# A change to a kernel

A Trainium2 kernel in Tile. Each change is traced through the code before it is run; then its result is given, and at the end why.

## The inputs

From the reference program:

~~~python
D_MODEL = 1024
BATCH = 1
SEQ = 512
DEPTH = 1
DEC_BATCH = 1
DEC_SEQ = 32
PAST_LEN = 1024
CHUNK = 64
Q_BLOCK = 128
DIFF_HEADS = 4
HEAD_DIM = 64
DIFF_WIDTH = DIFF_HEADS * 2 * HEAD_DIM
GMLP_GROUPS = 4
GMLP_CHUNK = 128
GMLP_GROUP_DIM = 128
GMLP_WIDTH = GMLP_GROUPS * GMLP_GROUP_DIM
MIX_WIDTH = DIFF_WIDTH + GMLP_WIDTH
IN_COLS = 3 * DIFF_WIDTH + 2 * GMLP_WIDTH
D_FF = 2816
N_MEM = 256
MEM_HEADS = 4
MEM_HEAD_DIM = D_MODEL // MEM_HEADS
LN_EPS = 1e-5
ALPHA = (2 * DEPTH) ** 0.25
BETA = (8 * DEPTH) ** -0.25
kernel_name = "hybrid_diffattn_gmlp_macaron_deepnorm_stream_step"
F32 = jnp.float32
_first_inputs = setup_inputs
_narrow_inputs = setup_inputs
~~~

The reference program's inputs, by name, type and shape:

~~~text
x_prompt: float32 [1, 512, 1024]
x_sample: float32 [1, 32, 1024]
cache_k: float32 [1, 1, 1024, 4, 2, 64]
cache_v: float32 [1, 1, 1024, 4, 128]
cache_mem_k: float32 [1, 1, 256, 4, 256]
cache_mem_v: float32 [1, 1, 256, 4, 256]
mem_prompt: float32 [1, 256, 1024]
ffn1_w_gu: float32 [1, 1024, 5632]
ffn1_w_down: float32 [1, 2816, 1024]
ln1_g: float32 [1, 1024]
ln1_b: float32 [1, 1024]
w_in: float32 [1, 1024, 2560]
lambda_q1: float32 [1, 64]
lambda_k1: float32 [1, 64]
lambda_q2: float32 [1, 64]
lambda_k2: float32 [1, 64]
subln_g: float32 [1, 128]
gmlp_ln_g: float32 [1, 512]
gmlp_ln_b: float32 [1, 512]
gmlp_ws: float32 [1, 4, 128, 128]
gmlp_bs: float32 [1, 4, 128]
w_out: float32 [1, 1024, 1024]
ln2_g: float32 [1, 1024]
ln2_b: float32 [1, 1024]
cross_wq: float32 [1, 1024, 1024]
cross_wk: float32 [1, 1024, 1024]
cross_wv: float32 [1, 1024, 1024]
cross_wo: float32 [1, 1024, 1024]
ln3_g: float32 [1, 1024]
ln3_b: float32 [1, 1024]
ffn2_w_gu: float32 [1, 1024, 5632]
ffn2_w_down: float32 [1, 2816, 1024]
ln4_g: float32 [1, 1024]
ln4_b: float32 [1, 1024]
~~~

## The kernel

This version passes the check below. Parts that the changes do not touch are left out, as marked.

~~~python
import itertools
import math
from contextlib import ExitStack
import concourse.bass as bass
import concourse.tile as tile
from concourse import mybir
from concourse.masks import make_identity
from concourse._compat import with_exitstack
F32 = mybir.dt.float32
F32R = mybir.dt.float32r
I32 = mybir.dt.int32
AF = mybir.ActivationFunctionType
ALU = mybir.AluOpType
AX = mybir.AxisListType
P = 128
D_MODEL = 1024
NK = 8
NP_TOK = 512
NS_TOK = 32
T = NP_TOK + NS_TOK
HALF = 272
HALVES = ((0, HALF), (HALF, T))
TOK_TILES = ((0, 128), (128, 128), (256, 128), (384, 128), (512, 32))
PIECES = {
    "ffn1": ((0, 6), (6, 14), (14, 22)),
    "ffn2": ((0, 2), (2, 8), (8, 14), (14, 22)),
}
HEADS = 4
HD = 64
PAST = 1024
NMEM = 256
ALPHA = 2.0 ** 0.25
LAM_INIT = 0.2
F32_MAX = 3.4e38
EPS = 1e-5
SLOPES = [2.0 ** (-2 * (h + 1)) for h in range(HEADS)]
CH = 1024
FIRST = 512
SEVEN = {"ffn1": range(2, 22), "ffn2": range(4, 22)}
SEVEN_DOWN = {"ffn1": (), "ffn2": ((2, 8), (8, 14))}
POOL_LN = (7,)
POOL_LAST = (6, 7)
POOL_W = {
    "ck": (1, 2),
    "cmk": (1,),
    "cmv": (0, 1),
    "cv": (3,),
    "gv": (0, 1),
    "k": (0, 3),
    "q": (1, 2, 3),
    "u": (1, 2, 3),
    "v": (0,),
    "wk": (1, 4, 5, 7),
    "wo": (0, 1, 4, 5, 6, 7),
    "wout": (1, 2, 5),
    "wq": (1, 4, 5, 7),
    "wv": (0, 1, 2, 3, 4, 6, 7),
}
POOL_W = [(k, i) for k, l in POOL_W.items() for i in l] + ["k", "mv", "v"]
GM_TAG = "scp"
SAMPLE_TAGS = ('pt', 'scp', 'acc', 'po')
ATT_TAG = "pt"
WOUT_K = (1, 4, 5, 7, 6, 0, 3, 2)
MID_ORDER = (
    "a0 a0 a0 a0 a0 a1 a0 a1 q2 a0 a0 a1 a0 a1 a1 a0 k2 a1 s0 a1 a1 a1 v1 a2 a1 q3 k3 a2 a2 a2 u1 a2 a2 "
    "a2 a2 w0 a3 a3 a2 a3 g1 x1 a3 a2 a3 a3 a3 n u0 a3 a3 s1 x0 u2 u3 m1 m3 m0 a3 m4 w1 x3 m2 y2 y1 x2 y0 "
    "y3"
).split()
MID_WEIGHTS = {"v1": (("v", 2), ("v", 3)), "g1": (("gv", 2), ("gv", 3))}
for _i in range(2):
# ... lines 71 to 76 left out
CROSS_ORDER = (
# ... lines 78 to 80 left out
CROSS_WEIGHTS = {"t": (("cmk", 0), ("cmk", 1)), "p": (("cmv", 0), ("cmv", 1))}
# ... lines 82 to 86 left out
def ffn_steps(tag):
    steps, m = [], 0
    for lo, hi in PIECES[tag]:
        while m < hi:
            n = 4 if tag == "ffn2" and m == 0 else 1
            steps.append((range(m, m + n),))
            m += n
        steps.append((lo, hi))
        if (lo, hi) in SEVEN_DOWN[tag]:
            steps.insert(-1, (range(m, m + 1),))
            m += 1
    return steps
def stream_order():
    order = []
    def folded(entries):
        order.extend(entries + entries[:4])
    def ffn(tag):
        for step in ffn_steps(tag):
            if len(step) == 1:
                gu = [(tag + s, m) for m in step[0] for s in "gu"]
                if len(step[0]) > 1:
                    folded(gu)
                else:
                    order.extend(gu)
            else:
                down = [(tag + "d", *step, m) for m in range(NK)]
                if step == PIECES[tag][-1]:
                    folded(down)
                else:
                    order.extend(down)
    ffn("ffn1")
    first = [("q", 0), ("k", 0), ("q", 1), ("k", 1)]
    order.extend(first + [("v", 0), ("v", 1), ("gv", 0), ("gv", 1)] + first)
    for step in MID_ORDER:
        order.extend(MID_WEIGHTS.get(step, ()))
    folded([("wout", m) for m in range(NK)])
    order.extend(("mem", i) for i in range(2))
    for step in CROSS_ORDER:
        order.extend(CROSS_WEIGHTS.get(step, ()))
    folded([("wo", m) for m in range(NK)])
    ffn("ffn2")
    return order
def by_seven(e):
    if e[0].endswith("d"):
        return e[1:3] in SEVEN_DOWN[e[0][:4]]
    return e[0][:4] in SEVEN and e[0][4:] in ("g", "u") and e[1] in SEVEN[e[0][:4]]
def second_of_seven(e):
    return by_seven(e) and (e[3] % 2 == 1 if e[0].endswith("d") else e[0][4] == "u")
def stream_size(e):
    return (e[2] - e[1]) * P if e[0].endswith("d") else CH
@with_exitstack
def layer_kernel(ctx, tc, d):
    nc = tc.nc
    V, S, G, PE, DMA = nc.vector, nc.scalar, nc.gpsimd, nc.tensor, nc.sync
    cnt = [0]
    def nm(s):
        cnt[0] += 1
        return f"{s}_{cnt[0]}"
    gp = ctx.enter_context(tc.tile_pool(name="gp", bufs=1))
    wp = ctx.enter_context(tc.tile_pool(name="wp", bufs=1))
    acc_pool = ctx.enter_context(tc.tile_pool(name="accp", bufs=2, space=bass.MemoryType.PSUM))
    aux_pool = ctx.enter_context(tc.tile_pool(name="auxp", bufs=2, space=bass.MemoryType.PSUM))
    def acc():
        return acc_pool.tile([P, 2, 512], F32, tag="acc", name=nm("acc"))
    def aux(tag):
        return aux_pool.tile([P, 512], F32, tag=tag, name=nm(tag), bufs=1)
    def scp():
        return aux_pool.tile([P, 512], F32, tag="scp", name=nm("scp"))
    def t1(dt=F32):
        return gp.tile([P, HALF], dt, tag="t1", name=nm("t1"), bufs=3)
    def lnt(tag, bufs, dt=F32):
        return gp.tile([P, HALF], dt, tag=tag, name=nm(tag), bufs=bufs)
    def tiny(w=8, dt=F32, tag="tiny"):
        return gp.tile([P, w], dt, tag=tag, name=nm(tag), bufs=16)
    order = stream_order()
    offs, o = {}, 0
    for e in order:
        if e not in offs:
            offs[e] = o
            o += P * stream_size(e)
    raws, split = {}, {}
    state = {"raw": 0, "split": 0, "next": 0}
    def pool_if(key):
        return G if key in POOL_W else V
    def copy_if(key, out, in_):
        if key in POOL_W:
            S.activation(out, in_, AF.Copy)
        else:
            V.tensor_copy(out, in_)
    def on_pool(i):
        return order[i] in POOL_W
    def parts(i, n):
        return [slice(0, FIRST), slice(FIRST, n)] if i == 0 else [slice(0, n)]
    def emit_raw(upto):
        while state["raw"] < min(upto, len(order)):
# ... lines 182 to 184 left out
            if second_of_seven(order[i]):
                raws[i] = load_sums(i, src)
                state["raw"] += 1
                continue
            t = wp.tile([P, CH], F32, tag="raw", name=nm("raw"), bufs=3)
            for c in parts(i, n):
                state["dma"] = DMA.dma_start(out=t[:, c], in_=src[:, c])
                if i == 0 and c.start == 0:
                    DMA.dma_start(out=D[0], in_=d["xT"][0])
            raws[i] = t
            state["raw"] += 1
    def split_w(src, n, eng):
        hi = wp.tile([P, CH], F32R, tag="whi", name=nm("whi"), bufs=4)
        lo = wp.tile([P, CH], F32R, tag="wlo", name=nm("wlo"), bufs=4)
        S.activation(hi[:, :n], src, AF.Copy)
        eng.tensor_tensor(out=lo[:, :n], in0=src, in1=hi[:, :n].bitcast(F32), op=ALU.subtract)
        return hi, lo
    def load_sums(i, up):
        fp = state["fp"]
        n = stream_size(order[i])
        gate = d["ws"][offs[order[i - 1]] : offs[order[i - 1]] + P * n].rearrange("(p n) -> p n", p=P)
        b0, b1 = slice(0, n // 2), slice(n // 2, n)
        s31 = fp.tile([P, CH], F32, tag="s31", name=nm("s31"), bufs=2)[:, :n]
        a22 = fp.tile([P, CH], F32, tag="a22", name=nm("a22"), bufs=1)[:, :n]
        DMA.dma_start(out=s31[:, b0], in_=gate[:, b0])
        DMA.dma_start(out=s31[:, b1], in_=up[:, b0])
        G.dma_start(out=s31, in_=up, accum_op=ALU.add)
        state["dma"] = DMA.dma_start(out=a22[:, b0], in_=up[:, b1])
        return s31, a22
    class Seven:
        def __init__(self, g, u):
            (self.s31, self.a22), self.w, self.done = u, {}, set()
            self.n = self.a22.shape[1] // 2
            self.g = g[:, : 2 * self.n]
        def step(self, f):
# ... lines 220 to 224 left out
            if f == "sums":
                turn(V.tensor_tensor(out=s2, in0=self.s31[:, n:], in1=self.g[:, :n], op=ALU.add))
                return
            src, names = {
# ... lines 229 to 233 left out
            if f == "D":
                hi, lo = (fp.tile([P, FIRST], F32R, tag=t, name=nm(t), bufs=1)[:, :n] for t in ("whi4", "wlo4"))
            else:
                hi, lo = (wp.tile([P, CH], F32R, tag=t, name=nm(t), bufs=4)[:, : 2 * n] for t in ("whi", "wlo"))
            turn(S.activation(hi, src, AF.Copy))
            turn(V.tensor_tensor(out=lo, in0=src, in1=hi.bitcast(F32), op=ALU.subtract))
            for j, b in enumerate(names):
                c = slice(j * n, (j + 1) * n)
# ... lines 242 to 244 left out
        def all(self):
            for f in ("sums", "A", "B", "C"):
                self.step(f)
            return self
    turns = {}
    def turn(ins, last=None):
        e = ins.ins.engine
        if not state.get("turns"):
            return ins
        if e in turns:
            tc.add_manual_dep(
                ins.ins, turns[e].ins.name,
                mybir.DependencyInfo(mybir.DependencyClass.NoSync, mybir.DependencyReason.DATA), reason="turn",
            )
        turns[e] = last or ins
        return ins
    def emit_split(upto):
        while state["split"] < min(upto, len(order)):
# ... lines 263 to 273 left out
            else:
                hi = wp.tile([P, CH], F32R, tag="whi", name=nm("whi"), bufs=4)
                lo = wp.tile([P, CH], F32R, tag="wlo", name=nm("wlo"), bufs=4)
# ... lines 277 to 284 left out
    def chunks(key, n=1, ahead=1):
        i = state["next"]
        assert order[i][0] == key, (order[i], key)
        state["next"] = i + n
        emit_raw(i + n + 2)
        emit_split(i + n + ahead)
        return [split.pop(j) for j in range(i, i + n)]
    def seven():
        i = state["next"]
        assert by_seven(order[i]) and by_seven(order[i + 1])
        state["next"] = i + 2
        emit_raw(i + 4)
        emit_split(i + 3)
        return split.pop(i).all(), split.get(i + 2)
    def mm3(ps, cols, wh, wl, xh, xl, first, last):
        for p_, (a, b) in zip(ps, cols):
            PE.matmul(p_, lhsT=wh, rhs=xh[:, a:b], start=first, stop=False)
        for p_, (a, b) in zip(ps, cols):
            PE.matmul(p_, lhsT=wh, rhs=xl[:, a:b], start=False, stop=False)
        for p_, (a, b) in zip(ps, cols):
            PE.matmul(p_, lhsT=wl, rhs=xh[:, a:b], start=False, stop=last)
    def proj(ps, cols, ch, xh, xl, nk, ko=None):
        wh, wl = ch
        for i, k in enumerate(ko or range(nk)):
            ks = slice(k * P, (k + 1) * P)
            mm3(ps, cols, wh[:, ks], wl[:, ks], xh[k], xl[k], i == 0, i == nk - 1)
    def const(shape, dt=F32, name=None):
        return gp.tile(shape, dt, name=nm(name or "const"))
    lnp = const([P, 64], name="lnp")
    XH = [gp.tile([P, T], F32R, name=nm("xh")) for _ in range(NK)]
    XL = [gp.tile([P, T], F32R, name=nm("xl")) for _ in range(NK)]
    D = [gp.tile([P, T], F32, name=nm("res")) for _ in range(NK)]
    def split_x(k):
        S.activation(XH[k], D[k], AF.Copy)
        V.tensor_tensor(out=XL[k], in0=D[k], in1=XH[k].bitcast(F32), op=ALU.subtract)
    emit_raw(1)
    for k in range(1, NK):
# ... lines 322 to 335 left out
    gains = lnp.rearrange("p (l s k) -> p l s k", s=2, k=NK)[:, :, 0]
    V.tensor_scalar(out=gains, in0=gains, scalar1=-0.5, scalar2=None, op0=ALU.mult)
    def rsqrt_cols(v, n, tag, w=P, inf=False):
        nv, y, t = tiny(tag=tag), tiny(8, I32, tag), tiny(tag=tag)
        if inf:
            finite = tiny(tag=tag)
            V.tensor_scalar(out=finite[:w, :n], in0=v[:w, :n], scalar1=F32_MAX, scalar2=None, op0=ALU.is_le)
            V.tensor_scalar(out=v[:w, :n], in0=v[:w, :n], scalar1=F32_MAX, scalar2=None, op0=ALU.min)
        V.tensor_scalar(out=nv[:w, :n], in0=v[:w, :n], scalar1=-0.5, scalar2=None, op0=ALU.mult)
        V.tensor_scalar(
            out=y[:w, :n], in0=v[:w, :n].bitcast(I32), scalar1=-0.5, scalar2=1597463007.0,
# ... lines 347 to 360 left out
    class PostNorm:
        def __init__(self, idx, order, alpha=1.0, last=False):
            self.idx, self.order, self.alpha, self.last = idx, order, alpha, last
            self.shift, self.s, self.q = {}, {}, {}
            self.prev, self.count = {}, [0, 0]
        def add(self, m, hf, ps):
# ... lines 367 to 395 left out
            if i == 0:
                self.prev[hf] = (dm, sq)
            elif i == NK - 1 and hf == 1:
                with tc.high_priority(offset=300):
                    PE.matmul(self.m, lhsT=ones1024, rhs=dm, start=False, stop=True)
                    PE.matmul(self.v, lhsT=ones1024, rhs=sq, start=False, stop=True)
            else:
                if i == 1:
                    self.s[hf], self.q[hf] = lnt("hp", 6), lnt("hp", 6)
                    s0, q0 = self.prev.pop(hf)
                else:
                    s0, q0 = self.s[hf], self.q[hf]
# ... lines 408 to 414 left out
        def finish(self, hf):
            a, b = HALVES[hf]
            on_pool = () if hf == 0 else POOL_LAST if self.last else POOL_LN
            mine = [m for m in self.order[hf] if m not in on_pool]
            early = mine[: 2 + hf]
            latest = []
            m2, f, r, ms = (lnt("ln", 4) for _ in range(4))
            def centre(m, eng=V, mean=self.m):
                dm = D[m][:, a:b]
                eng.tensor_tensor(out=dm, in0=dm, in1=mean, op=ALU.subtract)
# ... lines 425 to 439 left out
            def tile_out(m):
# ... lines 441 to 443 left out
                if m in on_pool:
# ... lines 445 to 448 left out
                    else:
                        S.activation(XH[m][:, a:b], dm, AF.Identity, scale=gc, bias=bc)
                        G.tensor_scalar(out=dm, in0=dm, scalar1=gc, scalar2=bc, op0=ALU.mult, op1=ALU.add)
                        G.tensor_tensor(
                            out=XL[m][:, a:b], in0=dm, in1=XH[m][:, a:b].bitcast(F32), op=ALU.subtract
                        )
                else:
                    with ExitStack() as es:
                        if hf == 1 and latest:
                            es.enter_context(tc.issue_after(latest.pop().ins))
                        if m not in early:
                            centre(m)
                        latest.append(
                            V.scalar_tensor_tensor(out=dm, in0=dm, scalar=gc, in1=f, op0=ALU.mult, op1=ALU.mult)
                        )
                    if self.last and hf == 1 and m == mine[-1]:
                        V.tensor_scalar(out=dm, in0=dm, scalar1=bc, scalar2=None, op0=ALU.add)
                    elif self.last:
                        S.activation(dm, dm, AF.Identity, bias=bc)
                    else:
                        S.activation(XH[m][:, a:b], dm, AF.Identity, bias=bc)
                        V.scalar_tensor_tensor(
                            out=XL[m][:, a:b], in0=dm, scalar=bc, in1=XH[m][:, a:b].bitcast(F32),
                            op0=ALU.add, op1=ALU.subtract,
                        )
# ... lines 474 to 479 left out
            def tile_after(m):
                with tc.issue_after(i_f.ins):
                    tile_out(m)
                if m == self.order[hf][-1]:
                    for dm, bc in biases:
                        G.tensor_scalar(out=dm, in0=dm, scalar1=bc, scalar2=None, op0=ALU.add)
            return [lambda m=m: tile_after(m) for m in self.order[hf]]
    FOLDED = [(0, 0), (0, 1), (1, 1), (1, 0)]
    FOLDED_ORDER = [[4 * g + j for f, g in FOLDED if f == hf for j in range(4)] for hf in range(2)]
    def folded(keys):
        held = {}
        for hf, g in FOLDED:
            for j in range(4):
                m = 4 * g + j
                if (hf, g) != (1, 1):
                    held[m] = chunks(keys[m])[0]
                yield m, hf, held.pop(m) if hf else held[m]
            if (hf, g) == (0, 0):
                held.clear()
    def proj_into_norm(key, xh, xl, nk, ln, ko=None):
        todo, share = [], 0
        for i, (m, hf, ch) in enumerate(folded([key] * NK)):
            if i % 2 == 0:
                ps = acc()
            proj([ps[:, i % 2, :HALF]], [HALVES[hf]], ch, xh, xl, nk, ko)
            issued = ln.add(m, hf, ps[:, i % 2, :HALF])
            if ln.count[hf] == NK:
                todo = ln.finish(hf)
                share = -(-NK // (2 * NK - 1 - i)) if hf == 0 else NK
            with ExitStack() as es:
                if hf == 1:
                    for ins in issued:
                        es.enter_context(tc.issue_after(ins.ins))
                for f in todo[:share]:
                    f()
            todo = todo[share:]
    def both(ch, xh, xl, nk):
        ps = acc()
        proj([ps[:, 0, :HALF], ps[:, 1, :HALF]], HALVES, ch, xh, xl, nk)
        return ps[:, :, :HALF]
    def v3(t_):
        return t_.rearrange("p (h n) -> p h n", n=HALF)
    def ffn(tag, ln, split_start, meanwhile=None):
        with tc.tile_pool(name=nm("ffn"), bufs=1) as fp:
            pieces, seven_down = PIECES[tag], SEVEN_DOWN[tag]
            H_bufs = 23 if seven_down else 16
            ft_bufs = 4 if seven_down else 2
            state["fp"] = fp
            def htile():
                return fp.tile([P, T], F32R, tag="H", name=nm("H"), bufs=H_bufs)
            def ftile(dt=F32):
                return fp.tile([P, T], dt, tag="ft", name=nm("ft"), bufs=ft_bufs)
            def split_h(hi, lo, src):
                turn(S.activation(hi, src, AF.Copy))
                turn(V.tensor_tensor(out=lo, in0=src, in1=hi.bitcast(F32), op=ALU.subtract))
            class Whole:
                def __init__(self):
                    self.hi, self.lo = htile(), htile()
                def begin(self):
                    self.f = ftile()
                    return self.f
                def part(self, cs):
                    split_h(self.hi[:, cs], self.lo[:, cs], self.f[:, cs])
                def steps(self):
                    return [lambda: self.part(slice(0, T))]
            class Pair:
                def block(self, f):
                    if f == "b11":
                        return self.e[:, h0], self.e[:, h1]
                    ts, cs = {
                        "b21": (self.o, h0), "b22": (self.o, h1),
                        "t1": (self.t13, h0), "t3": (self.t13, h1), "t4": (self.t42, h0), "t2": (self.t42, h1),
                    }[f]
                    return [t_[:, cs] for t_ in ts]
                def first(self):
                    self.e = htile()
                    split_h(self.e[:, h0], self.e[:, h1], self.fe[:, h0])
                    turn(
                        V.scalar_tensor_tensor(
                            out=self.fe[:, h0], in0=self.fe[:, h0], scalar=-1.0, in1=self.fe[:, h1],
                            op0=ALU.mult, op1=ALU.subtract,
                        )
                    )
                def o_split(self):
                    self.o, self.t42, self.t13 = ((htile(), htile()) for _ in range(3))
                    split_h(*self.o, self.fo)
                def t3(self):
                    turn(V.tensor_tensor(out=self.fe[:, h1], in0=self.fo[:, h1], in1=self.fe[:, h1], op=ALU.subtract))
                def t2_t4(self):
                    fe, fo = self.fe, self.fo
                    turn(
                        V.scalar_tensor_tensor(
                            out=fo[:, h1], in0=fe[:, h0], scalar=-1.0, in1=fo[:, h1], op0=ALU.mult, op1=ALU.subtract
                        )
                    )
                    turn(V.tensor_tensor(out=fo[:, h0], in0=fo[:, h0], in1=fo[:, h1], op=ALU.subtract))
                def t42_split(self):
                    split_h(*self.t42, self.fo)
                def t13_split(self):
                    split_h(*self.t13, self.fe)
            class Half:
                def __init__(self, pair, odd):
                    self.pair, self.odd = pair, odd
                def begin(self):
                    self.f = ftile()
                    if self.odd:
                        self.pair.fo = self.f
                    else:
                        self.pair.fe = self.f
                    return self.f
                def steps(self):
                    p = self.pair
                    return [p.o_split, p.t3, p.t2_t4, p.t42_split, p.t13_split] if self.odd else [p.first]
                def part(self, cs):
                    if cs.stop == T:
                        for f in self.steps():
                            f()
            def gate_up(h, cs, pg, pu):
                ft = h.begin() if cs.start == 0 else h.f
                fv = ft[:, cs].rearrange("p (h n) -> p h n", n=HALF)
                S.activation(fv, pg, AF.Silu)
                V.scalar_tensor_tensor(out=fv, in0=fv, scalar=0.5, in1=pu, op0=ALU.mult, op1=ALU.mult)
                h.part(cs)
            B = {}
            def combine():
                for f in ("t2", "t3", "t1", "t4"):
                    B[f] = [fp.tile([P, 4, HALF], F32R, name=nm("tb")) for _ in range(2)]
                for k in range(4):
                    b11, b12 = D[k][:, :HALF], D[k][:, HALF:]
                    b21, b22 = D[k + 4][:, :HALF], D[k + 4][:, HALF:]
                    t = {f: part() for f in B}
                    for f, x0, x1 in (
                        ("t1", b11, b12), ("t2", t["t1"], b22), ("t3", b22, b12), ("t4", b21, t["t2"])
                    ):
                        if f in ("t1", "t2"):
                            V.scalar_tensor_tensor(
                                out=t[f], in0=x0, scalar=-1.0, in1=x1, op0=ALU.mult, op1=ALU.subtract
                            )
                        else:
                            G.tensor_tensor(out=t[f], in0=x0, in1=x1, op=ALU.subtract)
                        S.activation(B[f][0][:, k], t[f], AF.Copy)
                        V.tensor_tensor(
                            out=B[f][1][:, k], in0=t[f], in1=B[f][0][:, k].bitcast(F32), op=ALU.subtract
                        )
            def block(f, k):
                if f in B:
                    return [t_[:, k] for t_ in B[f]]
                kk = k + 4 * (f[1] == "2")
                cs = slice(*HALVES[int(f[2]) - 1])
                return XH[kk][:, cs], XL[kk][:, cs]
            def product(ps, w, f, first, blocks=block, nk=NK // 2):
                wh, wl = w
                chain = []
                for k in range(nk):
                    ks = slice(k * P, (k + 1) * P)
                    xh, xl = blocks(f, k)
                    for i, (w_, x_) in enumerate(((wh, xh), (wh, xl), (wl, xh))):
                        chain.append(
                            PE.matmul(
                                ps, lhsT=w_[:, ks], rhs=x_, start=first and k + i == 0, stop=k == nk - 1 and i == 2,
                                skip_group_check=True,
                            )
                        )
                turn(chain[0], chain[-1])
            def part():
                return lnt("hp", 6)
            tail, units = [], itertools.count()
            def finish_tail(n=9):
                for f in tail[:n]:
                    f()
                del tail[:n]
            h0, h1 = slice(0, HALF), slice(HALF, T)
            def pair_of_tiles():
                now, nxt = seven()
                state["turns"] = True
                pa, px, py = scp()[:, :HALF], acc()[:, 0, :HALF], aux(("pt", "po")[next(units) % 2])[:, :HALF]
                return now, (nxt.step if isinstance(nxt, Seven) else lambda f: None), (pa, px, py)
            def gate_up_seven(h):
                now, step, (pa, px, py) = pair_of_tiles()
                w = now.w
                s1, u2, y1 = (part() for _ in range(3))
                product(pa, w["a11"], "b11", True)
                finish_tail(1)
                now.step("D")
                turn(S.activation(s1, pa, AF.Copy))
                finish_tail(1)
                product(px, w["s2"], "t2", True)
                turn(V.tensor_tensor(out=u2, in0=px, in1=s1, op=ALU.subtract))
                step("sums")
                step("A")
                product(py, w["s3"], "t3", True)
                turn(V.tensor_tensor(out=y1, in0=py, in1=s1, op=ALU.subtract))
                finish_tail(2)
                product(pa, w["a12"], "b21", False)
                ht = h.begin()
                turn(S.activation(ht[:, h0], pa, AF.Silu))
                product(px, w["s1"], "t1", False)
                turn(V.tensor_tensor(out=y1, in0=px, in1=y1, op=ALU.add))
                step("B")
                finish_tail(1)
                step("C")
                product(py, w["a22"], "t4", False)
                turn(V.tensor_tensor(out=u2, in0=py, in1=u2, op=ALU.add))
                turn(
                    V.scalar_tensor_tensor(
                        out=ht[:, h0], in0=ht[:, h0], scalar=0.5, in1=u2, op0=ALU.mult, op1=ALU.mult
                    )
                )
                finish_tail(1)
                product(px, w["s4"], "b22", False)
                rest = [*tail]
                tail.clear()
                def tail1():
                    turn(V.tensor_tensor(out=s1, in0=px, in1=s1, op=ALU.subtract))
                def tail2():
                    turn(S.activation(ht[:, h1], s1, AF.Silu))
                    turn(
                        V.scalar_tensor_tensor(
                            out=ht[:, h1], in0=ht[:, h1], scalar=-0.5, in1=y1, op0=ALU.mult, op1=ALU.mult
                        )
                    )
                tail.extend((tail1, tail2, *rest, *h.steps()))
            def down_seven(m, pairs):
                now, step, (pa, px, py) = pair_of_tiles()
                w = now.w
                s1, u2, y1 = (part() for _ in range(3))
                def mul(ps, w_, f, first):
                    product(ps, w_, f, first, lambda f_, k: pairs[k].block(f_), len(pairs))
                def add(eng, dst, a_, op):
                    turn(eng.tensor_tensor(out=dst, in0=dst, in1=a_, op=op))
                mul(pa, w["a11"], "b11", True)
                finish_tail(1)
                now.step("D")
                turn(S.activation(s1, pa, AF.Copy))
                finish_tail()
                mul(px, w["s2"], "t2", True)
                turn(V.tensor_tensor(out=u2, in0=px, in1=s1, op=ALU.subtract))
                step("sums")
                step("A")
                mul(py, w["s3"], "t3", True)
                turn(V.tensor_tensor(out=y1, in0=py, in1=s1, op=ALU.subtract))
                mul(pa, w["a12"], "b21", False)
                add(V, D[m][:, h0], pa, ALU.add)
                mul(px, w["s1"], "t1", False)
                turn(V.tensor_tensor(out=y1, in0=px, in1=y1, op=ALU.add))
                add(G, D[m + 1][:, h1], y1, ALU.subtract)
                step("B")
                step("C")
                mul(py, w["a22"], "t4", False)
                turn(V.tensor_tensor(out=u2, in0=py, in1=u2, op=ALU.add))
                add(V, D[m + 1][:, h0], u2, ALU.add)
                mul(px, w["s4"], "b22", False)
                def tail1():
                    turn(V.tensor_tensor(out=s1, in0=px, in1=s1, op=ALU.subtract))
                    add(G, D[m][:, h1], s1, ALU.add)
                tail.append(tail1)
            def is_seven():
                i = state["next"]
                return i < len(order) and by_seven(order[i])
            hs, pairs = {}, {}
            def new_tiles(lo, hi):
                by_pairs = (lo, hi) in seven_down
                for m in range(lo, hi):
                    if not by_pairs:
                        hs[m] = None
                    elif m % 2 == 0:
                        pairs[m] = Pair()
                        hs[m], hs[m + 1] = Half(pairs[m], 0), Half(pairs[m], 1)
            def tile_of(m):
                if hs[m] is None:
                    hs[m] = Whole()
                return hs[m]
            for lo, hi in pieces:
                new_tiles(lo, hi)
            for step in ffn_steps(tag):
                if len(step) == 1:
                    m = step[0][0]
                    if len(step[0]) > 1:
                        for j, hf, ch in folded([tag + "g", tag + "u"] * 4):
                            if j % 2 == 0:
                                ps = acc()
                            proj([ps[:, j % 2, :HALF]], [HALVES[hf]], ch, XH, XL, NK)
                            if j % 2:
                                gate_up(
                                    tile_of(j // 2), slice(*HALVES[hf]), ps[:, 0:1, :HALF], ps[:, 1:2, :HALF]
                                )
                        combine()
                    elif m in SEVEN[tag]:
                        gate_up_seven(tile_of(m))
                    else:
                        if m == 0:
                            combine()
                        pg = both(chunks(tag + "g")[0], XH, XL, NK)
                        pu = both(chunks(tag + "u")[0], XH, XL, NK)
                        gate_up(tile_of(m), slice(0, T), pg, pu)
                else:
                    lo, hi = step
                    nk = hi - lo
                    if step in seven_down:
                        for m in range(0, NK, 2):
                            down_seven(m, [pairs[k] for k in range(lo, hi, 2)])
                    elif step != pieces[-1]:
                        for m in range(NK):
                            if meanwhile and lo == 0 and m == 1:
                                with tc.issue_after(state["dma"].ins):
                                    meanwhile(ftile)
                            ps = both(
                                chunks(tag + "d")[0], [hs[k].hi for k in range(lo, hi)],
                                [hs[k].lo for k in range(lo, hi)], nk,
                            )
                            V.scalar_tensor_tensor(
                                out=v3(D[m]), in0=v3(D[m]), scalar=ALPHA if lo == 0 else 1.0, in1=ps,
                                op0=ALU.mult, op1=ALU.add,
                            )
                    else:
                        proj_into_norm(
                            tag + "d", [hs[k].hi for k in range(lo, hi)], [hs[k].lo for k in range(lo, hi)], nk, ln
                        )
                if not is_seven():
                    finish_tail()
                    turns.clear()
                    state["turns"] = False
    mid_consts = tc.tile_pool(name="midc", bufs=1)
    mc = mid_consts.__enter__()
    base = mc.tile([P, 512], F32, name="base")
    base_s = mc.tile([P, 512], F32, name="base_s")
    base_n = mc.tile([P, NS_TOK], F32, name="base_n")
    gcol = mc.tile([P, 1], F32, name="gcol")
    cvec = mc.tile([P, 1], F32, name="cvec")
    comb = mc.tile([P, 64], F32, name="comb")
    grow = mc.tile([P, 512], F32, name="grow")
    brow = mc.tile([P, 512], F32, name="brow")
    bsr = mc.tile([P, 4, P], F32, name="bsr")
    gcols = mc.tile([P, 4], F32, name="gcols")
    bcols = mc.tile([P, 4], F32, name="bcols")
    wsh = mc.tile([P, 4, P], F32R, name="wsh")
    wsl = mc.tile([P, 4, P], F32R, name="wsl")
    nlam = mc.tile([P, 1], F32, name="nlam")
    slope_s = [mc.tile([P, 1], F32, name=f"slope_s{pr}") for pr in range(2)]
    def mid_constants(temp):
        def neg_abs(dst, w, pats):
            ti = temp(I32)[:, :512]
            for p0, p1, b_ in pats:
                G.iota(ti[p0:p1, :w], pattern=[[-1, w]], base=b_, channel_multiplier=1)
            V.tensor_copy(dst, ti[:, :w])
            V.scalar_tensor_tensor(out=dst, in0=dst, scalar=-1.0, in1=dst, op0=ALU.mult, op1=ALU.min)
# ... lines 826 to 831 left out
        l2, le = tiny(), tiny()
        lw = t1()
        for j in range(2):
            V.tensor_tensor(
# ... lines 836 to 842 left out
        V.tensor_tensor(out=nlam, in0=le[:, 1:2], in1=le[:, 0:1], op=ALU.subtract)
        V.tensor_scalar(out=nlam, in0=nlam, scalar1=-LAM_INIT, scalar2=None, op0=ALU.add)
        DMA.dma_start(out=gcol, in_=d["subln"])
        V.tensor_scalar(out=gcol, in0=gcol, scalar1=1.0 - LAM_INIT, scalar2=None, op0=ALU.mult)
        G.memset(cvec, 1.0)
        for j in (1, 3):
# ... lines 849 to 856 left out
        DMA.dma_start(out=grow, in_=d["glng"].partition_broadcast(P))
        V.tensor_scalar(out=grow, in0=grow, scalar1=0.5, scalar2=None, op0=ALU.mult)
        DMA.dma_start(out=brow, in_=d["glnb"].partition_broadcast(P))
        DMA.dma_start(out=bsr, in_=d["gbs"].partition_broadcast(P))
# ... lines 861 to 869 left out
        V.tensor_tensor(out=wsl, in0=wsf, in1=wsh.bitcast(F32), op=ALU.subtract)
        DMA.dma_start(out=gcols, in_=d["glngc"])
        V.tensor_scalar(out=gcols, in0=gcols, scalar1=0.25, scalar2=None, op0=ALU.mult)
        DMA.dma_start(out=bcols, in_=d["glnbc"])
        V.tensor_scalar(out=bsr, in0=bsr, scalar1=0.5, scalar2=None, op0=ALU.mult)
        V.tensor_scalar(out=bcols, in0=bcols, scalar1=64.0, scalar2=None, op0=ALU.mult)
        sums = scp()
        for i, w_ in enumerate((wsh, wsl)):
            PE.matmul(sums, lhsT=ones128, rhs=w_.rearrange("p g t -> p (g t)"), start=i == 0, stop=i == 1)
        for g in range(4):
# ... lines 880 to 882 left out
            )
    ffn("ffn1", PostNorm(0, FOLDED_ORDER), False, mid_constants)
    with tc.tile_pool(name="mid", bufs=1) as mp:
        def mt(tag, bufs, w=512, dt=F32):
            return mp.tile([P, w], dt, tag=tag, name=nm(tag), bufs=bufs)
        def psum(tag):
            return acc()[:, 0] if tag == "acc" else scp() if tag == "scp" else aux(tag)
        O = [mp.tile([P, T], F32, name=nm("o")) for _ in range(HEADS)]
        M = mp.tile([P, 4, T], F32, name="M")
        GT = mp.tile([P, 5, 512], F32, name="GT")
        QS = [[mp.tile([P, 2, P], F32R, name=nm("qs")) for _ in range(2)] for _ in range(2)]
# ... lines 894 to 896 left out
        KN, VT = {}, {}
        def qk_tiles():
            return [mp.tile([P, T], F32R, tag="qk", name=nm("qk"), bufs=8) for _ in range(4)]
        def q_out(h, qk, ps, cs):
            qs = 0.125 / SLOPES[h]
            qh, ql = qk[0], qk[1]
            S.activation(v3(qh[:, cs]), ps, AF.Copy, scale=qs)
            V.scalar_tensor_tensor(
                out=v3(ql[:, cs]), in0=ps, scalar=qs, in1=v3(qh[:, cs]).bitcast(F32),
                op0=ALU.mult, op1=ALU.subtract,
            )
        def q_done(h, qk):
            hp = h % 2
            for m in range(2):
                rows = slice(64 * m, 64 * m + 64)
                c = 64 * hp + 32 * m
                for src, dst in zip(qk[:2], QS[h // 2]):
                    G.tensor_copy(dst[rows, hp, c : c + 32], src[rows, NP_TOK:T])
        def split_out(f, hi, lo, ps, cs):
            S.activation(v3(f[:, cs]), ps, AF.Copy)
            copy_if("kh", hi[:, cs], f[:, cs])
            pool_if("k").tensor_tensor(out=lo[:, cs], in0=f[:, cs], in1=hi[:, cs].bitcast(F32), op=ALU.subtract)
        def k_done(h, qk, kf):
            DMA.dma_start(out=d["kT"][h], in_=kf)
            kn = [mp.tile([P, NS_TOK], F32R, name=nm("kn"), tag="kn", bufs=4) for _ in range(2)]
            for t_, s_ in zip(kn, qk[2:]):
                G.tensor_copy(t_, s_[:, NP_TOK:T])
            KN[h] = kn
        def tok_major(ch, ps, tt):
            a, w = TOK_TILES[tt]
            for k in range(NK):
                wh, wl = (c[:, (k % 4) * 256 : (k % 4) * 256 + 256] for c in ch[k // 4])
                if tt == 4:
# ... lines 930 to 932 left out
                    PE.matmul(ps[: 2 * w], lhsT=XS[:, k], rhs=wh, start=k == 0, stop=last)
                    if not last:
                        PE.matmul(ps[:w], lhsT=XS[:, k, :w], rhs=wl, start=False, stop=False)
                    continue
                xh, xl = XH[k][:, a : a + w], XL[k][:, a : a + w]
                PE.matmul(ps[:w], lhsT=xh, rhs=wh, start=k == 0, stop=False)
                PE.matmul(ps[:w], lhsT=xh, rhs=wl, start=False, stop=False)
                PE.matmul(ps[:w], lhsT=xl, rhs=wh, start=False, stop=k == NK - 1)
        def summed(ps, tt):
            w = TOK_TILES[tt][1]
            f = t1()[:w, :256]
            S.activation(f, ps[:w], AF.Copy)
            if tt == 4:
                V.tensor_tensor(out=f, in0=ps[w : 2 * w], in1=f, op=ALU.add)
            return f
        def v_tiles(pr, ch, tts):
            vt = VT.setdefault(pr, [])
            for n_, tt in enumerate(tts):
# ... lines 951 to 955 left out
                vt_ = mp.tile([P, 2, 2, P], F32R, tag="vt", name=nm("vt"), bufs=6)
# ... lines 957 to 963 left out
        def gelu2(out, x, tmp):
            S.activation(tmp, x, AF.Square, scale=math.sqrt(0.044715))
            V.scalar_tensor_tensor(out=tmp, in0=tmp, scalar=1.0, in1=x, op0=ALU.add, op1=ALU.mult)
            S.activation(tmp, tmp, AF.Tanh, scale=math.sqrt(2.0 / math.pi))
            V.scalar_tensor_tensor(out=out, in0=tmp, scalar=1.0, in1=x, op0=ALU.add, op1=ALU.mult)
        def gv_tiles(c, ch, tts):
            for n_, tt in enumerate(tts):
                a, w = TOK_TILES[tt]
                if n_ % 2 == 0:
                    ps2 = acc()
                ps = ps2[:, n_ % 2, :256]
                tok_major(ch, ps, tt)
                gelu2(GT[:w, tt, c * 256 : (c + 1) * 256], summed(ps, tt) if tt == 4 else ps[:w], t1()[:w, :256])
        def gate_norm():
            mv, v = mt("mv", 1, 16), tiny(tag="tyg")
# ... lines 979 to 989 left out
            for tt, (a, w) in enumerate(TOK_TILES):
# ... lines 991 to 995 left out
                if tt == 4:
                    vn = mt("t2", 3)[:w]
                    G.tensor_tensor(out=vn, in0=ge, in1=grow[:w], op=ALU.mult)
                    G.tensor_tensor(out=vn, in0=vn, in1=brow[:w], op=ALU.add)
                    DMA.dma_start(out=d["vn"], in_=vn)
        def gate_mix(tt):
            w = TOK_TILES[tt][1]
            ge = GT[:w, tt]
            vh, vl = mt("t2", 3, dt=F32R), mt("t2", 3, dt=F32R)
            S.activation(vh[:w], ge, AF.Copy)
            V.tensor_tensor(out=vl[:w], in0=ge, in1=vh[:w].bitcast(F32), op=ALU.subtract)
# ... lines 1007 to 1019 left out
        ALL = slice(0, T)
        def head_q(h):
            QK[h] = qk_tiles()
            q_out(h, QK[h], both(chunks("q")[0], XH, XL, NK), ALL)
            q_done(h, QK[h])
        def head_k(h):
            split_out(O[h], QK[h][2], QK[h][3], both(chunks("k")[0], XH, XL, NK), ALL)
            k_done(h, QK[h], O[h])
# ... lines 1028 to 1107 left out
        SW = (512, 512, NS_TOK)
        def sample_scores(pr):
            ck = chunks("ck", 2)
            E = [mt("t2", 3), mt("t2", 3), mt("En", 1, NS_TOK)]
# ... lines 1112 to 1153 left out
            sT, sn = mp.tile([P, 8, 2, 64], F32R, name=nm("sT"), tag="sT"), mp.tile([P, 1, 2, 64], F32R, name=nm("sn"), tag="sn")
# ... lines 1155 to 1192 left out
        def u_proj(g):
            gelu2(v3(M[:, g]), both(chunks("u")[0], XH, XL, NK), v3(mt("tu", 2, T)))
        QK = {h: qk_tiles() for h in range(2)}
        def first_qk(hf):
            cs = slice(*HALVES[hf])
            for h in range(2):
                ps = acc()
                for j, key in enumerate("qk"):
                    proj([ps[:, j, :HALF]], [HALVES[hf]], chunks(key)[0], XH, XL, NK)
                q_out(h, QK[h], ps[:, 0:1, :HALF], cs)
                split_out(O[h], QK[h][2], QK[h][3], ps[:, 1:2, :HALF], cs)
                if hf == 1:
                    q_done(h, QK[h])
                    k_done(h, QK[h], O[h])
        first_qk(0)
        XS = mt("tu", 2, T, F32R)[:, : NK * 2 * NS_TOK].rearrange("p (k c) -> p k c", k=NK)
# ... lines 1209 to 1211 left out
        held = chunks("v", 2), chunks("gv", 2)
# ... lines 1213 to 1217 left out
        def split_mix(k, tiles, src):
            S.activation(tiles[0], src, AF.Copy)
            pool_if(("mix", k)).tensor_tensor(out=tiles[1], in0=src, in1=tiles[0].bitcast(F32), op=ALU.subtract)
            mixed[k] = tiles
        def mix_head(h):
            split_mix(h, [mp.tile([P, T], F32R, tag="qk", name=nm("qk"), bufs=8) for _ in range(2)], O[h])
        def mix_gated(g):
            for tt, n_, w in ((0, 4, P), (4, 1, NS_TOK)):
                gm = GT[:, tt : tt + n_, g * P : g * P + w]
                um = M[:, g, tt * P : tt * P + n_ * w].rearrange("p (c t) -> p c t", t=w)
                pool_if(("gated", g)).tensor_tensor(out=um, in0=um, in1=gm, op=ALU.mult)
            split_mix(4 + g, (XH[g], XL[g]), M[:, g])
# ... lines 1230 to 1252 left out
    with tc.tile_pool(name="cross", bufs=1) as cp:
        def t3(dt=F32):
            return cp.tile([P, 512], dt, tag="t3", name=nm("t3"), bufs=3)
        def ptile():
            return cp.tile([P, 512], F32R, tag="pt", name=nm("pt"), bufs=10)
        def qt():
            return cp.tile([P, T], F32R, tag="cq", name=nm("cq"), bufs=24)
        MTH, MTL = [], []
# ... lines 1261 to 1271 left out
        MKH = cp.tile([P, NK, NMEM], F32R, name="mkh")
        MKL = cp.tile([P, NK, NMEM], F32R, name="mkl")
        def mem_keys(m):
            ps = acc()[:, 0]
            proj([ps[:, :NMEM]], [(0, NMEM)], chunks("wk")[0], MTH, MTL, NK)
            mf = t1()
            S.activation(mf[:, :NMEM], ps[:, :NMEM], AF.Copy)
            DMA.dma_start(out=d["mkT"][m], in_=mf[:, :NMEM])
            copy_if("mkh", MKH[:, m], mf[:, :NMEM])
            pool_if("mk").tensor_tensor(out=MKL[:, m], in0=mf[:, :NMEM], in1=MKH[:, m].bitcast(F32), op=ALU.subtract)
        MVH = [cp.tile([P, D_MODEL], F32R, name=nm("mvh")) for _ in range(2)]
        MVL = [cp.tile([P, D_MODEL], F32R, name=nm("mvl")) for _ in range(2)]
# ... lines 1284 to 1300 left out
        def q_proj(m):
            qh, ql = qt(), qt()
            ps = both(chunks("wq")[0], XH, XL, NK)
            S.activation(v3(qh), ps, AF.Copy, scale=0.0625)
            V.scalar_tensor_tensor(
                out=v3(ql), in0=ps, scalar=0.0625, in1=v3(qh).bitcast(F32), op0=ALU.mult, op1=ALU.subtract
            )
            q[m] = (qh, ql)
        done = []
        started = {}
        def q_half(m, hf):
            if hf == 0:
                q[m] = qt(), qt()
                started[m] = chunks("wq")[0]
            cs = slice(*HALVES[hf])
            ps = acc()[:, 0, :HALF]
            proj([ps], [HALVES[hf]], started[m], XH, XL, NK)
            qh, ql = (t_[:, cs] for t_ in q[m])
            S.activation(qh, ps, AF.Copy, scale=0.0625)
            V.scalar_tensor_tensor(
                out=ql, in0=ps, scalar=0.0625, in1=qh.bitcast(F32), op0=ALU.mult, op1=ALU.subtract
            )
# ... lines 1323 to 1347 left out
        PT = {}
        def cross_scores(h, hf):
            ps = scp()
            for b in range(2):
                a = (2 * hf + b) * P
                for dt_ in range(2):
                    kk = 2 * h + dt_
                    for j, (q_, k_) in enumerate(((0, MKH), (0, MKL), (1, MKH))):
                        PE.matmul(
                            ps[:, b * NMEM : (b + 1) * NMEM], lhsT=q[kk][q_][:, a : a + P], rhs=k_[:, kk],
                            start=dt_ == 0 and j == 0, stop=dt_ == 1 and j == 2,
                        )
            PT[h, hf] = softmax_T(ps, 2)
# ... lines 1361 to 1379 left out
        def sample_cross_scores():
            QC = [[qt()[:, :512].rearrange("p (k c) -> p k c", c=P) for _ in range(2)] for _ in range(2)]
# ... lines 1382 to 1441 left out
    def a(name):
        return np.asarray(inputs[name])
    x = np.concatenate([a("x_prompt")[0], a("x_sample")[0]], 0)
    xT = np.ascontiguousarray(x.T).reshape(NK, P, T)
    def mtile(w, c0):
        k = w.shape[0] // P
        return w[:, c0 : c0 + P].reshape(k, P, P).transpose(1, 0, 2).reshape(P, k * P)
    def ktile(w, c0, i):
        return w[2 * i * P : 2 * (i + 1) * P, c0 : c0 + 512].reshape(2, P, 512).transpose(1, 0, 2).reshape(P, CH)
    def rows4(w, i):
        return w[4 * i * P : 4 * (i + 1) * P].reshape(4, P, 256).transpose(1, 0, 2).reshape(P, CH)
# ... lines 1453 to 1463 left out
    def block(e):
        k = e[0]
        if k.startswith("ffn"):
            f, s = k[:4], k[4]
            if s == "d":
                ks = range(e[1], e[2])
                if by_seven(e):
                    ks = [*ks[::2], *ks[1::2]]
                return mtile(np.concatenate([dn[f][k_ * P : (k_ + 1) * P] for k_ in ks]), e[3] * P)
            return mtile(gu[f], e[1] * P + (dff if s == "u" else 0))
        if k in ("q", "k", "u"):
            return mtile(w_in, {"q": 0, "k": 512, "u": 1536}[k] + e[1] * P)
        if k in ("v", "gv"):
            c0 = (1024 if k == "v" else 2048) + 256 * (e[1] // 2)
            return rows4(w_in[:, c0 : c0 + 256], e[1] % 2)
        if k in sq:
            return mtile(sq[k], e[1] * P)
        if k == "wv":
            return ktile(wv, 512 * (e[1] // 4), e[1] % 4)
        if k == "ck":
            return ckT[e[1]]
        if k == "cv":
            return rows4(cv[:, 2 * (e[1] // 2) : 2 * (e[1] // 2) + 2].reshape(PAST, 256), e[1] % 2)
        if k == "mem":
            return memT[4 * e[1] : 4 * e[1] + 4].transpose(1, 0, 2).reshape(P, CH)
        if k == "cmk":
            return cmkT[4 * e[1] : 4 * e[1] + 4].transpose(1, 0, 2).reshape(P, CH)
        if k == "cmv":
            return cmv[e[1] * P : (e[1] + 1) * P]
        raise KeyError(k)
# ... lines 1494 to 1508 left out
OUTS = {
# ... lines 1510 to 1516 left out
def kernel(**inputs):
# ... lines 1518 to 1522 left out
    for name, arr in pack(inputs).items():
        arrays[f"in_{name}"] = arr
        d[name] = nc.dram_tensor(f"in_{name}", arr.shape, mybir.dt.from_np(arr.dtype), kind="ExternalInput").ap()
    for name, shape in OUTS.items():
        d[name] = nc.dram_tensor(f"out_{name}", shape, F32, kind="ExternalOutput").ap()
# ... lines 1528 to 1548 left out
~~~

## The check

Each version is built for the chip and then run in the instruction-level simulator with its race detector on. The run must end, and the outputs must be finite and agree with the reference within bounds. A version can fail by a data race, a semaphore race, a deadlock, NaN or inf, wrong values, a read of memory that it has not written, or a refusal by the build. The simulator fills memory that was never written with NaN and refuses most reads of bytes that still belong to an earlier tile. Tile gives a tile its slot at its first write; tiles of one tag take their slots in the order in which the code first writes them, while other ready work may be reordered; a deadlock over slots is found when the kernel is built. The race detector takes semaphore waits and drains, with what follows from them, as order. Queue order serves between TensorE's matmuls and transposes, except in the row-tile case below; on another engine it does not order a compute instruction's write after an earlier compute instruction's read, whatever the distance. It also counts as data races, when nothing orders them, two engines on one PSUM bank and 32-partition quadrant, reads included; two matmuls from different row tiles of one tiling mode into one bank and quadrant; and two Pool instructions in which different Q7 cores both read or both write the same 16 partitions, the cores being counted from each operand's start partition. A wait on an engine's compute instruction covers its earlier compute instructions. Most reads of SBUF or PSUM bytes last written under another tensor's name are refused, padding included.

## Change 1, to the kernel above

~~~diff
--- before.py
+++ after.py
@@ -22,7 +22,7 @@
 HALVES = ((0, HALF), (HALF, T))
 TOK_TILES = ((0, 128), (128, 128), (256, 128), (384, 128), (512, 32))
 PIECES = {
-    "ffn1": ((0, 6), (6, 14), (14, 22)),
+    "ffn1": ((0, 2), (2, 8), (8, 14), (14, 22)),
     "ffn2": ((0, 2), (2, 8), (8, 14), (14, 22)),
 }
 HEADS = 4
@@ -37,7 +37,7 @@
 CH = 1024
 FIRST = 512
 SEVEN = {"ffn1": range(2, 22), "ffn2": range(4, 22)}
-SEVEN_DOWN = {"ffn1": (), "ffn2": ((2, 8), (8, 14))}
+SEVEN_DOWN = {"ffn1": ((2, 8), (8, 14)), "ffn2": ((2, 8), (8, 14))}
 POOL_LN = (7,)
 POOL_LAST = (6, 7)
 POOL_W = {
@@ -522,8 +522,8 @@
     def ffn(tag, ln, split_start, meanwhile=None):
         with tc.tile_pool(name=nm("ffn"), bufs=1) as fp:
             pieces, seven_down = PIECES[tag], SEVEN_DOWN[tag]
-            H_bufs = 23 if seven_down else 16
-            ft_bufs = 4 if seven_down else 2
+            H_bufs = 23 if split_start else 22
+            ft_bufs = 4 if split_start else 3
             state["fp"] = fp
             def htile():
                 return fp.tile([P, T], F32R, tag="H", name=nm("H"), bufs=H_bufs)
@@ -602,12 +602,12 @@
                 h.part(cs)
             B = {}
             def combine():
-                for f in ("t2", "t3", "t1", "t4"):
+                for f in ("t2", "t3", "t4"):
                     B[f] = [fp.tile([P, 4, HALF], F32R, name=nm("tb")) for _ in range(2)]
                 for k in range(4):
                     b11, b12 = D[k][:, :HALF], D[k][:, HALF:]
                     b21, b22 = D[k + 4][:, :HALF], D[k + 4][:, HALF:]
-                    t = {f: part() for f in B}
+                    t = {f: part() for f in (*B, "t1")}
                     for f, x0, x1 in (
                         ("t1", b11, b12), ("t2", t["t1"], b22), ("t3", b22, b12), ("t4", b21, t["t2"])
                     ):
@@ -617,11 +617,23 @@
                             )
                         else:
                             G.tensor_tensor(out=t[f], in0=x0, in1=x1, op=ALU.subtract)
+                        if f == "t1":
+                            continue
                         S.activation(B[f][0][:, k], t[f], AF.Copy)
                         V.tensor_tensor(
                             out=B[f][1][:, k], in0=t[f], in1=B[f][0][:, k].bitcast(F32), op=ALU.subtract
                         )
+            def t1_late(k):
+                t = part()
+                turn(
+                    V.scalar_tensor_tensor(
+                        out=t, in0=D[k][:, :HALF], scalar=-1.0, in1=D[k][:, HALF:], op0=ALU.mult, op1=ALU.subtract
+                    )
+                )
+                split_h(XH[k][:, HALF:], XL[k][:, HALF:], t)
             def block(f, k):
+                if f == "t1":
+                    return XH[k][:, HALF:], XL[k][:, HALF:]
                 if f in B:
                     return [t_[:, k] for t_ in B[f]]
                 kk = k + 4 * (f[1] == "2")
@@ -765,6 +777,10 @@
                                 )
                         combine()
                     elif m in SEVEN[tag]:
+                        if m == SEVEN[tag][0]:
+                            tail.extend(
+                                (lambda: [t1_late(k) for k in (0, 1)], lambda: [t1_late(k) for k in (2, 3)])
+                            )
                         gate_up_seven(tile_of(m))
                     else:
                         if m == 0:
~~~

### Trace

1. The diff, hunk by hunk:
 - `PIECES["ffn1"]` becomes four pieces. This alters `ffn_steps("ffn1")`, `stream_order` and the down-projection shapes.
 - `SEVEN_DOWN["ffn1"]` becomes `((2, 8), (8, 14))`. `Pair`/`Half` and `down_seven` now run in ffn1.
 - `H_bufs` becomes 23 if `split_start`, else 22. `ft_bufs` becomes 4 or 3. Both are slot counts of SBUF tags `H` and `ft`.
 - `combine` keeps `tb` tiles for t2, t3 and t4 only (6 tiles instead of 8), and t1 stays a temporary `hp` tile.
 - `t1_late(k)` writes one `hp` tile and overwrites `XH[k][:, HALF:]`, `XL[k][:, HALF:]`; `block("t1", k)` reads those.
 - At the first seven-product unit, `tail` receives two closures that call `t1_late` for k = 0..3.

2. Steps of ffn1 by hand. Piece (0,2): m=0, m=1, then down (0,2). Piece (2,8): m=2..7, then (2,8) is appended and `steps.insert(-1, (range(m, m + 1),))` puts m=8 before it. Piece (8,14): m=9..13, then m=14 is inserted, then (8,14). Piece (14,22): m=15..21, then the last down. The stream uses the same function and `by_seven` reads the same table, so the order asserted in `chunks` and `seven` follows. A down entry has 6·128 = 768 columns, within CH = 1024; the D operand is 384 wide, within FIRST = 512.

3. Space in ffn1, bytes per partition. Pool `ffn`: H 22·2176 = 47872; ft 3·2176 = 6528; tb 6·4352 = 26112; s31 and a22 12288; whi4 and wlo4 4096; sum 96896. `midc`: 7·2048 + 384 + about 224 = 14944. Printed `gp` parts: 52224 + 256 + 3264 + 6528 + 4352 = 66624. `wp`: 12288 + 32768 = 45056. Sum 223520, plus small tiles, some of them left out. The old ffn2, with the same `gp` and `wp`, had 50048 + 8704 + 34816 + 12288 + 4096 = 109952, sum 221632, and it built. Growth over that sum is 1888 bytes. The Trainium skill (SBUF page) gives 224 KiB = 229376 active per partition, and about 208 KiB usable after the descriptor scratch; the passing version's sum already exceeds 208 KiB. That leaves at most 5856 bytes for the rest: the descriptor scratch, `tiny` tags at 512 each and a few 128-column constants. A refusal is not shown by the printed lines, though the exact total cannot be formed.

4. `t1_late` operands: fp32 SBUF reads of `D[k]`, a VectorE write to `hp`, a ScalarE copy to F32R and a VectorE subtract. All are legal. Does anything still need the old b12 in `XH[0..3][:, HALF:]`? `gate_up_seven` reads b11, b21 and b22, which map to kk 0..3 first half, kk 4..7 first half and kk 4..7 second half; b12 is not in the list. The last readers are the plain units m=0,1 (ffn2: folded m=0..3), all earlier in code, and Tile orders the overwrite after them. At m=2, `tail` holds both closures; the first two `finish_tail(1)` calls run them before `product(px, w["s1"], "t1", False)`. The data is written in time under its own name.

5. Does `D[k]` still hold the layer input when `t1_late` reads it? `combine()` runs at m=0. Down (0,2) then executes, for m=0..7, `V.scalar_tensor_tensor(out=v3(D[m]), in0=v3(D[m]), scalar=ALPHA if lo == 0 else 1.0, in1=ps, ...)`. Only afterwards does m=2 queue `t1_late`. So t1 becomes −(D'₁₁ + D'₁₂) with D' = 1.189·x plus the first piece's down product, while t2, t3 and t4 come from x. In ffn2 the step list is range(0,4), (0,2), then m=4 = `SEVEN[tag][0]`, so the same happens. The seven-product identity no longer holds: a 19 % scale error in one operand of s1·t1, plus a foreign term. Finite and wrong, if the kernel gets to run.

6. Tag `ft` with 3 slots. During an even m+1, `ht` is first written after four tail entries (tail1, tail2, o_split, t3), while the old fe and fo are still live: 3 tiles. During the next odd unit, tail1, tail2, t13_split and first have run before `h.begin()` is written, so fe and fo are released: 2 live. Three slots suffice.

7. Tag `H` with 22 slots. A `Pair` takes e (1) and o, t42, t13 (2 each) = 7 tiles. The three pairs of (2,8) make 21. The inserted m=8 is an even `Half`; its `first` takes 1 tile in `down_seven(0)`. Total 22: fits exactly. The Wholes of m=0,1 were released after down (0,2).

8. Second seven-down piece. Pairs 8, 10 and 12 hold 21 tiles. The inserted m=14 belongs to piece (14,22), not in `seven_down`, so `tile_of(14)` gives `Whole()` with `self.hi, self.lo = htile(), htile()`: 23 tiles. ffn1 is called with `split_start` False, so `H_bufs` is 22. ffn2, where the same steps occur, had 23 in the passing code.

9. Can one of the 21 be released before `lo` of m=14 is written? After gate_up 14 the tail is tail1, tail2, the remaining t13_split, then `h.steps()`. In `down_seven(0, ...)`, `finish_tail(1)` runs tail1 and `finish_tail()` runs the rest, up to 9, so `split_h(hi, lo, ...)` is emitted before `mul(px, w["s2"], "t2", True)`. `hi` takes slot 22. Every pair tile is read in each of `down_seven` 0, 2, 4 and 6: e by b11; o by b21, b22; t13 by t1, t3; t42 by t2, t4. The earliest release is thus e after the first product of the m=6 call.

10. Can TensorE reach m=6 while the `lo` subtract waits? Its V instruction goes through `turn`, and the next V instruction, `V.tensor_tensor(out=u2, in0=px, in1=s1, ...)`, gets a manual dependency on it. Each later turned V instruction follows in that chain. So px of m=0 is never read by V. `px` is an `acc` tile with 2 slots: m=0 and m=2 take both, and m=4 cannot write its px until m=0's is released. TensorE's turned chain puts m=6 behind m=4. The cycle closes: `lo` waits for an H slot, the slot for the m=6 products, those for the px slot of m=0, and that for V instructions chained behind `lo`. Later ready work cannot bypass it, since the edges are explicit.

11. Could the leftover tail entry shift `lo` past the call? After tail1 come tail2, one rest entry and one Whole step: 3 entries, under n=9. They all run in the first call. The cycle stands.

12. Ranking. The slot cycle in step 10 holds on every schedule and is found when the kernel is built, before any value exists. The wrong t1 of step 5 would be met only in a run. Space is the smaller doubt. The forecast is a deadlock over tag `H` in ffn1, at the `lo` tile of m=14.

Verdict before the run: it deadlocks (chance of passing: 2 in 100).

### Result

The version deadlocked.

~~~text
DeadlockException: Deadlock detected!
Tile s31_509_3109 (needed by I-3111, InstDMACopy from kernel.py::209) is waiting for a slot of tag 's31' of pool 'ffn_34' (bufs=2); all of that tag's slots are held by s31_475_2894, s31_492_3004.
Tile a22_493_3005 (needed by I-3009, InstDMACopy from kernel.py::212) is waiting for a slot of tag 'a22' of pool 'ffn_34' (bufs=1); all of that tag's slots are held by a22_476_2895.
Tile raw_525_3212 (needed by I-3213, InstDMACopy from kernel.py::191) is waiting for a slot of tag 'raw' of pool 'wp' (bufs=3); all of that tag's slots are held by raw_474_2892, raw_491_3002, raw_508_3107.
Tile H_449_2751 (needed by I-2926, InstTensorTensor from kernel.py::534) is waiting for a slot of tag 'H' of pool 'ffn_34' (bufs=22); all of that tag's slots are held by H_286_1684, H_375_2270, H_376_2271, H_377_2272, H_378_2273, H_379_2274, H_380_2275, H_399_2412, H_418_2543, H_419_2544, H_420_2545, H_421_2546, H_422_2547, H_423_2548, H_442_2685, H_448_2750, H_463_2818, H_464_2819, H_465_2820, H_466_2821, H_467_2822, H_468_2823.
If the tiles on a line above must be live at the same time, raise bufs= for their tag or give some of them another tag.
  line 1544, in kernel: with tile.TileContext(nc, schedule_with_timeline_sim=True) as tc:
~~~

## Trying a fix

Steps 8 to 10 found this: `H_449_2751` at kernel.py::534 is the `lo` of m=14, and the 22 held tiles are its `hi`, `H_448_2750`, and 21 `Pair` tiles. Step 5's updated `D` in `t1_late` stands behind it and is mended too.

~~~diff
--- before.py
+++ after.py
@@ -93,5 +93,5 @@
             m += n
         steps.append((lo, hi))
-        if (lo, hi) in SEVEN_DOWN[tag]:
+        if (lo, hi) in SEVEN_DOWN[tag] and (tag == "ffn2" or m < 14):
             steps.insert(-1, (range(m, m + 1),))
             m += 1
@@ -778,8 +778,4 @@
                         combine()
                     elif m in SEVEN[tag]:
-                        if m == SEVEN[tag][0]:
-                            tail.extend(
-                                (lambda: [t1_late(k) for k in (0, 1)], lambda: [t1_late(k) for k in (2, 3)])
-                            )
                         gate_up_seven(tile_of(m))
                     else:
@@ -796,4 +792,7 @@
                             down_seven(m, [pairs[k] for k in range(lo, hi, 2)])
                     elif step != pieces[-1]:
+                        if lo == 0:
+                            for k in range(4):
+                                t1_late(k)
                         for m in range(NK):
                             if meanwhile and lo == 0 and m == 1:
~~~

In ffn1 m=14 now follows down (8,14), so its two `H` tiles are written after the 21 pair tiles have had their last reads; m=8 still fits at 22. `t1_late` reads `D` before down (0,2) changes it and after the last b12 product. The stream order follows `ffn_steps`. No tile is added, so space is unchanged. Doubts remain over left-out stream lines, the accuracy of seven-product downs in ffn1 and an unknown space total. Chance of passing: 80 in 100.

The patched version passed the check.

The run confirms that the patched order builds and passes; the patched version was not run on a chip. By the code the patch cures both faults named: the first hunk mends the slot cycle, and the other two move `t1_late`. The two mends were not tested apart. It gives up m=14's gate and up products ahead of down `(8, 14)` in ffn1, and the spreading of `t1_late` over the first seven-product unit. `H_bufs` 23 in ffn1 would cost 2176 bytes, more than the partition has left.

## Why change 1 failed

A tile's first write needs a free slot of its tag. If order edges, explicit or from data dependences, put the work that would free one behind that write, no schedule exists. The counts come from `Pair`, `Whole` and `H_bufs`. The edges within VectorE and within TensorE come from `turn`, and the edge between the two is the reuse of `px`, which TensorE may write again only after VectorE has read it. Before the change, ffn1 had no pairs, and ffn2, which ran this order, had 23 slots.

The second fault has its own rule: the operands of one seven-product unit must be formed from the same values. Before the change `combine` formed t1 together with t2, t3 and t4, ahead of the down products that update `D`.

On a chip. The build stops while the instructions are being ordered, so no program exists and nothing reaches a chip.

The trace in hindsight. Steps 7 to 9 decided it, and their counts hold.

Step 10 reaches the right cycle but misplaces where TensorE stops. "`m=0 and m=2 take both`" of the `acc` slots is false: TensorE already stops in the m=0 call, at `mul(px, w["s1"], "t1", False)`, since that product has to follow V's blocked read of `px`; m=2 writes no `px`. No `acc` tile appears in the message.

The sums of steps 3 and 6 recount correctly. The pass shows that the patched version fits, with 22 `H` slots in ffn1. The second fault, step 5's t1 taken from an updated `D`, was never met in a run: the failing version did not build, and the patched version calls `t1_late` before the `lo == 0` down products.

To carry over. When a change lowers `bufs` for a tag or brings an existing schedule under a smaller count, count the live tiles at each piece boundary, including splits deferred in `tail`. Then check whether order edges, explicit or from data dependences, put the releasing work behind the write that waits. When a computation is moved later, check that its inputs still hold the same values.
